# A change to a kernel

A Trainium2 kernel in raw Bass. Each change is traced through the code before it is run; then its result is given, and at the end why.

## The inputs

From the reference program:

~~~python
D_MODEL = 1024
BATCH = 1
SEQ = 1024
DEPTH = 1
DEC_BATCH = 8
DEC_SEQ = 4
PAST_LEN = 8192
PAGE_SIZE = 128
POOL_WIDTH = D_MODEL // 2
POOL_WINDOWS = (2, 4, 8, 16)
N_POOL_GROUPS = len(POOL_WINDOWS)
POOL_GROUP = POOL_WIDTH // N_POOL_GROUPS
POOL_PAD = max(POOL_WINDOWS) - 1
N_HEADS = 8
N_KV_HEADS = 2
HEAD_DIM = 64
GQA_GROUP = N_HEADS // N_KV_HEADS
ATTN_WIDTH = N_HEADS * HEAD_DIM
WINDOW = 128
ATTN_BLOCK = 128
D_FF = 4 * D_MODEL
RMS_EPS = 1e-6
NEG_INF = -1e30
IN_SIZES = (POOL_WIDTH, ATTN_WIDTH, N_KV_HEADS * HEAD_DIM, N_KV_HEADS * HEAD_DIM, D_MODEL, D_MODEL)
IN_SPLITS = tuple(int(s) for s in np.cumsum(IN_SIZES)[:-1])
IN_WIDTH = int(sum(IN_SIZES))
kernel_name = "hybrid_pool_swa_gated_decoder_step"
_drawn_inputs = setup_inputs
def setup_inputs(seed: int = 0) -> dict:
    key = jax.random.key(seed)
    ks = jax.random.split(key, 24)
    f32 = jnp.float32
    nrm = lambda k, shape, s: jax.random.normal(k, shape, f32) * s
    return {
        "x_prompt": nrm(ks[0], (BATCH, SEQ, D_MODEL), 1.0),
        "x_sample": nrm(ks[1], (DEC_BATCH, DEC_SEQ, D_MODEL), 1.0),
        "cache_k": nrm(ks[2], (DEPTH, DEC_BATCH, WINDOW, N_KV_HEADS, HEAD_DIM), 1.0),
        "cache_v": nrm(ks[3], (DEPTH, DEC_BATCH, WINDOW, N_KV_HEADS, HEAD_DIM), 1.0),
        "state_pool": nrm(ks[4], (DEPTH, DEC_BATCH, POOL_PAD, POOL_WIDTH), 1.0),
        "c_prompt": nrm(ks[5], (BATCH, D_MODEL), 1.0),
        "c_sample": nrm(ks[6], (DEC_BATCH, D_MODEL), 1.0),
        "w_ada": nrm(ks[7], (DEPTH, D_MODEL, 6 * D_MODEL), 0.5 * D_MODEL ** -0.5),
        "b_ada": nrm(ks[8], (DEPTH, 6 * D_MODEL), 0.01),
        "norm1_g": 1.0 + nrm(ks[9], (DEPTH, D_MODEL), 0.05),
        "w_in": nrm(ks[10], (DEPTH, D_MODEL, IN_WIDTH), D_MODEL ** -0.5),
        "w_pool": nrm(ks[11], (DEPTH, N_POOL_GROUPS, POOL_GROUP, POOL_GROUP), POOL_GROUP ** -0.5),
        "pool_scale": 1.0 + nrm(ks[12], (DEPTH, POOL_WIDTH), 0.1),
        "attn_sinks": nrm(ks[13], (DEPTH, N_HEADS), 1.0),
        "w_a": nrm(ks[14], (DEPTH, POOL_WIDTH, D_MODEL), POOL_WIDTH ** -0.5),
        "w_b": nrm(ks[15], (DEPTH, ATTN_WIDTH, D_MODEL), ATTN_WIDTH ** -0.5),
        "w_out": nrm(ks[16], (DEPTH, D_MODEL, D_MODEL), D_MODEL ** -0.5),
        "norm2_g": 1.0 + nrm(ks[17], (DEPTH, D_MODEL), 0.05),
        "w_up": nrm(ks[18], (DEPTH, D_MODEL, D_FF), D_MODEL ** -0.5),
        "w_down": nrm(ks[19], (DEPTH, D_FF, D_MODEL), D_FF ** -0.5),
        "final_g": 1.0 + nrm(ks[20], (D_MODEL,), 0.05),
    }
def setup_inputs(seed=0):
    import zlib
    import numpy as np
    out = dict(_drawn_inputs(seed))
    spreads = {}
    factors = {'b_ada': 3.522, 'pool_scale': 3.581, 'attn_sinks': 8.0, 'norm2_g': 2.732}
    for name, (base, spread) in spreads.items():
        noise = np.random.default_rng([zlib.crc32(name.encode()), seed]).standard_normal(out[name].shape)
        drawn = base * np.exp(spread * noise) if base else spread * noise
        out[name] = __import__('jax').numpy.asarray(drawn.astype(out[name].dtype))
    for name, factor in factors.items():
        out[name] = (out[name] * factor).astype(out[name].dtype)
    return out
~~~

## The kernel

This version passes the check below. Parts that the changes do not touch are left out, as marked.

~~~python
import concourse.bass as bass
from concourse import mybir
from contextlib import ExitStack
F32 = mybir.dt.float32
F32R = mybir.dt.float32r
ALU = mybir.AluOpType
ACT = mybir.ActivationFunctionType
AX = mybir.AxisListType
P = 128
D = 1024
DK = D // P
TP = 1024
NB, NT = 8, 4
TS = NB * NT
T = TP + TS
# ... lines 16 to 18 left out
BLK = TP // P
HD, NH, NKV = 64, 8, 2
G = NH // NKV
WIN = 128
DFF = 4 * D
PW = D // 2
NG = 4
PAD = 15
NMOD = 6 * DK
NC = 1 + NB
# ... lines 29 to 33 left out
Z_ROW = (KZ, VZ, 0, 1, 2, 3, 4, 5, 6, 7)
# ... lines 35 to 94 left out
Y = [(tok, 1, r) for tok in range(2) for r in range(3)] + [(tok, 0, r) for tok in range(2) for r in range(3)]
Y_AT = [len(TURNS) - 1 - k for k in (10, 9, 8, 6, 4, 3, 2, 1, 0)]
def unit_dmas(u):
    if 2 <= u < 6:
# ... lines 99 to 105 stand in the diff
H2_T = [(tok, x) for tok in range(2) for x in (T1, T3, T2, T4)]
H2_H = [(0, x) for x in (X11, X12, X22, X21, T1, T2, T3, T4)] + [(1, x) for x in (X11, T1, X22, T3, T2, X21, T4)]
H2_DVE = {2: (("mul", 0, X11), ("mul", 0, X12)), 3: (("mul", 0, X22), ("mul", 0, X21)), 4: (("sum", 0, T1), ("sum", 0, T3)),
          5: (("sum", 0, T2), ("sum", 0, T4)), 6: (("low", 0, X11), ("low", 0, X12)), 7: (("low", 0, X22), ("low", 0, X21))}
# ... lines 110 to 112 left out
H2_ACT = {2: (("shift", 0, X11), ("shift", 0, X12)), 3: (("shift", 0, X22), ("shift", 0, X21)), 5: (("high", 0, X11), ("high", 0, X12)),
          6: (("high", 0, X22), ("high", 0, X21)), 7: (("high", 0, T1),)}
F2_ACT = {0: (("high", 0, T2),), 1: (("high", 0, T3),), 2: (("high", 0, T4),), 3: (("shift", 1, X11),), 4: (("shift", 1, X12), ("shift", 1, X22)),
          5: (("shift", 1, X21),), 6: (("high", 1, X11),), 7: (("high", 1, T1),), 8: (("high", 1, X22),), 9: (("high", 1, T3),), 10: (("high", 1, T2),),
# ... lines 117 to 122 left out
class Chain:
    def __init__(self, eng, sem):
        self.eng, self.sem, self.k = eng, sem, 0
    def step(self, ins):
        self.k += 1
        ins.then_inc(self.sem, 1)
        self.eng.wait_ge(self.sem, self.k)
# ... lines 130 to 137 left out
def hybrid_decoder_step(nc, a, outs):
    y_p, y_s, nk_p, nv_p, npool_p, nk_s, nv_s, npool_s = outs
    ctx = ExitStack()
    with ctx:
        def sem(name):
            return ctx.enter_context(nc.semaphore(name))
# ... lines 144 to 146 left out
        def at(name, offset, shape, dt=F32):
            size = 4
            for s in shape[1:]:
                size *= s
            assert offset % 32 == 0 and offset + size <= arena_bytes, (name, offset, size)
            return nc.alloc_sbuf_tensor_at(name, shape, dt, offset=arena_at + offset)
        ROW = 4 * T
        RA, RB, RC, RD = 0, 8 * ROW, 16 * ROW, 32 * ROW
        RE = RC + 10 * ROW
# ... lines 156 to 169 left out
        mod = small("mod", [P, NMOD, NC])
# ... lines 171 to 178 left out
        smp_t = small("smp_t", [P, DK, NB, NT])
        m_ffn = m
        vec = small("vec", [P, 68])
        gain1 = small("gain1", [P, DK, NC])
        pool_s = small("pool_s", [P, NG, NB, PAD + NT])
        inv_cnt = small("inv_cnt", [P, NG, 16])
        sink_p = small("sink_p", [P, NH])
        sink_s = small("sink_s", [P, NKV])
        mx = small("mx", [P, 2, G])
        nmx = small("nmx", [P, 2, G])
        dsk = small("dsk", [P, 2, G])
        esk = small("esk", [P, 2, G])
        rsum = small("rsum", [P, 2, G])
        rden = small("rden", [P, 2, G])
# ... lines 193 to 196 left out
        R = small("R", [P, T])
        m += ROW
        sq_x = at("sq_x", m_pool + ROW, [P, D])
        win_a = at("win_a", m_pool, [P, TP])
        win_b = at("win_b", m_pool + 4096, [P, TP])
        win_sa = at("win_sa", m_pool + 8192, [P, NB, PAD + NT])
        win_sb = at("win_sb", m_pool + 8192 + 608, [P, NB, PAD + NT])
        poolp_out = at("poolp_out", m_pool + 2048, [P, 512])
        pools_out = at("pools_out", m_pool + 4096, [P, 512])
        pool_tail = at("pool_tail", m_pool + 6144, [P, NG, NB * PAD])
# ... lines 207 to 219 left out
        up_raw = [at(f"up_raw{k}", RR + 2048 * k, [P, 4, P]) for k in range(6)]
        m1_t = at("m1_t", RR + 12288, [P, 2, HB])
        m5_t = at("m5_t", RR + 12288 + 2 * HB4, [P, 2, HB])
        R2 = [at(f"R2{k}", RR + 12288 + 2 * HB4 * k, [P, 2 * HB]) for k in range(2)]
# ... lines 224 to 229 stand in the diff
        a_lo = at("a_lo", RB + 4 * ROW, [P, 4, T], F32R)
        x1 = at("x1", RA, [P, DK, T])
        X_AT = [[RB + 14 * ROW * tok + 2 * ROW * ((x + tok) % 7) for x in range(7)] for tok in range(2)]
        xh = [[at(f"xh{tok}_{x}", X_AT[tok][x], [P, 4, HB], F32R) for x in range(7)] for tok in range(2)]
# ... lines 234 to 247 left out
        x_in = [at(f"x_in{b}", RB + 4096 * b, [P, D]) for b in range(BLK)] + [at("x_in8", RE + 8192, [P, D])]
        xT = at("xT", RC, [P, DK, T])
        z = at("z", RC, [P, 10, T])
# ... lines 251 to 253 left out
        c_row = at("c_row", RE, [P, D])
        c_sil = at("c_sil", RE + 4096, [P, D])
        nrm = at("nrm", RE, [P, 2, TP])
# ... lines 257 to 261 left out
        kc = at("kc", RE, [P, NB, P])
        vc = at("vc", RE + 4096, [P, NB, P])
        bias_s = at("bias_s", RE + 8192, [P, NKV, SK])
        vs_lo = at("vs_lo", RE, [P, NB, P], F32R)
        vs_hi = at("vs_hi", RE + 8192, [P, NB, P], F32R)
        kv_out = at("kv_out", RE + 20480, [P, 512])
        qs_hi = at("qs_hi", RE + 22528, [P, 4, TS], F32R)
        qs_lo = at("qs_lo", RE + 23040, [P, 4, TS], F32R)
        vn_hi = at("vn_hi", RE + 23552, [P, P], F32R)
        vn_lo = at("vn_lo", RE + 24064, [P, P], F32R)
        pr = at("pr", RE, [P, 2, G, 2 * P])
        pT = at("pT", RE + 8192, [P, NKV, 2, G * P])
        d_hi = at("d_hi", RE + 16384, [P, T], F32R)
        d_lo = at("d_lo", RE + 20608, [P, T], F32R)
# ... lines 276 to 283 left out
        k_hi = at("k_hi", RD + 4096, [P, TP], F32R)
        k_lo = at("k_lo", RD + 8192, [P, TP], F32R)
        g_out = at("g_out", RD + 12288, [P, 2, T])
# ... lines 287 to 289 left out
        g_in = at("g_in", RD, [P, 2, 2, T])
# ... lines 291 to 299 left out
        gates_d = nc.dram_tensor("gates_scratch", [8, P, 2, T], F32, kind="Internal").ap()
        ff_d = nc.dram_tensor("ff_scratch", [2, 7, P, 2, 8, HB], F32, kind="Internal").ap()
        xT_d = nc.dram_tensor("xT_scratch", [P, DK, T], F32, kind="Internal").ap()
        ready = [sem(f"ready{b}") for b in range(8)]
        free = [sem(f"free{b}") for b in range(8)]
        w_in = [sem("w_in0"), sem("w_in1")]
        w_hi_done, w_lo_done = sem("w_hi_done"), sem("w_lo_done")
        c_in, v_in, st_in, tab_in = sem("c_in"), sem("v_in"), sem("st_in"), sem("tab_in")
        const_done, c_sig, c_silu, pad_done = sem("const_done"), sem("c_sig"), sem("c_silu"), sem("pad_done")
        x_land = [sem(f"x_land{b}") for b in range(9)]
        x_sq, xt_saved = sem("x_sq"), sem("xt_saved")
# ... lines 311 to 317 stand in the diff
        kv_copied, ks_hi_done, ks_done, qs_done, vs_done = sem("kv_copied"), sem("ks_hi_done"), sem("ks_done"), sem("qs_done"), sem("vs_done")
        ss_nmax, ss_exp, ss_p, pst_hi_done = sem("ss_nmax"), sem("ss_exp"), sem("ss_p"), sem("pst_hi_done")
        qk_hi_done, qk_lo_done = sem("qk_hi_done"), sem("qk_lo_done")
# ... lines 321 to 343 left out
        def cols(t):
            return slice(TC[t], TC[t] + TW[t])
# ... lines 346 to 396 left out
        def _(pe):
# ... lines 398 to 409 left out
            def turn_vectors():
                pe.wait_ge(c_silu, 1)
# ... lines 412 to 422 left out
            def spread(g):
                wait(pe, free[g], take(g, ("R", g)))
                pe.wait_ge(diag_done, g + 1)
                n = 3 if g < 2 else 2
                last = mm(psum[:, g, 0:n * P], ones[:, :], diag1[:, 3 * g:3 * g + n, :], start=True, stop=True)
                if g == 2:
                    last = mm(psum[:, g, n * P:TW[2]], ones[0:TS, :], diag1[0:TS, BLK, 0:TS], start=True, stop=True)
                last.then_inc(ready[g], 1)
            for b in range(BLK + 1):
                rows = P if b < BLK else TS
                pe.wait_ge(x_land[b], 16)
                for hf in range(2):
                    bank = 4 + 2 * (b % 2) + hf
                    wait(pe, free[bank], take(bank, ("x", b, hf)))
                    for q in range(4):
                        j = 4 * hf + q
# ... lines 439 to 442 left out
                if b in (5, 8):
                    spread(b // 3 - 1)
# ... lines 445 to 457 left out
            def pair_rows(p):
                pe.wait_ge(ada_in[p % 2], 32 * (p // 2 + 1))
                ada_rows(("row", p), p % 2)
# ... lines 461 to 468 stand in the diff
                    pair_rows(k // 2 + 1)
                for s in range(2):
                    if k == 0:
# ... lines 472 to 487 stand in the diff
                    if hf == 0:
                        pe.wait_ge(kvc_in, 32)
                    for q in range(4):
                        last = nc.tensor.transpose(psum[:, 3 + hf, q * P:(q + 1) * P], kc[:, 4 * hf + q, :], ident[:, :])
                    last.then_inc(ready[3 + hf], 1)
                wait(pe, free[5], take(5, "kv"))
                for q, (row, c0, n) in enumerate(((KZ, TP - P, P), (VZ, TP - P, P), (KZ, TP, TS), (VZ, TP, TS))):
                    last = nc.tensor.transpose(psum[0:n, 5, q * P:(q + 1) * P], z[:, row, c0:c0 + n], ident[:, :])
                last.then_inc(ready[5], 1)
            def sample_scores(kv):
                h = slice(kv * HD, (kv + 1) * HD)
# ... lines 499 to 504 left out
            def sample_probs(kv):
                pe.wait_ge(ss_p, kv + 1)
                for q, bank in enumerate((4, 5, 3)):
                    wait(pe, free[bank], take(bank, ("st", kv, q)))
                    for c in range(4 * q, min(4 * q + 4, 9)):
                        n = P if c < NB else TS
                        last = nc.tensor.transpose(psum[0:n, bank, (c % 4) * P:(c % 4 + 1) * P], ps[:, kv, c * P:c * P + n], ident[:, :])
                    last.then_inc(ready[bank], 1)
            def sample_weigh(kv):
# ... lines 514 to 517 left out
                for c in range(NB):
                    mm3(psum[:, 6, 0:P], vs_hi[:, c, :], vs_lo[:, c, :], pst_hi[:, c, :], pst_lo[:, c, :], c == 0, False)
                mm3(psum[:, 6, 0:P], vn_hi[0:TS, :], vn_lo[0:TS, :], pst_hi[0:TS, NB, :], pst_lo[0:TS, NB, :], False, True).then_inc(ready[6], 1)
# ... lines 521 to 525 left out
            for u in range(2, N_Z):
                for t in range(3):
                    i = 3 * (u - 2) + t
                    if i - 1 in REST_AT:
                        rest_turn(REST_AT[i - 1])
                    if i in REST_AT:
# ... lines 532 to 727 left out
        def _(act):
# ... lines 729 to 733 left out
            def freed(name):
                bank, n = turn[name]
                act.wait_ge(free[bank], n + 1)
            def f(t):
                return t.bitcast(F32)
# ... lines 739 to 748 left out
                fn(weights(u)[0][:, 0:(NG if u == W_P else DK), :], w_raw[u % 2][:, 0:(NG if u == W_P else DK), :], ACT.Copy).then_inc(w_hi_done, 1)
            act.dma_start(c_row[0:1, :], a["c_prompt"]).then_inc(c_in, 16)
            act.dma_start(c_row[1:NC, :], a["c_sample"]).then_inc(c_in, 16)
# ... lines 752 to 761 stand in the diff
                act.wait_ge(const_done, 4)
                cv_free = there("cv")
                fn(c_pad[:, :, 0:NC], psum[:, 3, 0:P].rearrange("p (j c) -> p j c", c=16)[:, :, 0:NC], ACT.Copy).then_inc(pad_done, 1)
                fn(vec[:, :], psum[:, 3, P:P + 68], ACT.Copy).then_inc(cv_free, 1)
                state_free = there("state")
                fn(pool_s[:, :, :, 0:PAD], psum[:, 2, 0:480].rearrange("p (g b r) -> p g b r", g=NG, b=NB), ACT.Copy).then_inc(state_free, 1)
            def x_copy(b):
                n = P if b < BLK else TS
                for hf in range(2):
                    done = there(("x", b, hf))
                    fn(xT[:, 4 * hf:4 * hf + 4, b * P:b * P + n], psum[:, 4 + 2 * (b % 2) + hf, :].rearrange("p (j c) -> p j c", c=P)[:, :, 0:n], ACT.Copy).then_inc(done, 1)
            def r_copy(g):
                done = there(("R", g))
                fn(R[:, cols(g)], psum[:, g, 0:TW[g]], ACT.Copy).then_inc(done, 1)
# ... lines 776 to 782 left out
                if b == 4:
                    vector_copies()
            r_copy(0)
# ... lines 786 to 810 stand in the diff
                act.wait_ge(ss_nmax, kv + 1)
                fn(ps[:, kv, :], ps[:, kv, :], ACT.Exp, bias=nmx[:, kv, 0:1], accum_out=rsum[:, kv, 0:1])
                fn(esk[:, kv, 0:1], dsk[:, kv, 0:1], ACT.Exp).then_inc(ss_exp, 1)
            for u in range(2, N_Z):
# ... lines 815 to 819 left out
                for t in range(3):
                    i = 3 * (u - 2) + t
                    if i in REST_AT:
                        n = REST_AT[i]
                        row_copy(("rest", n), n % 2, ("rturned", n - 2) if n >= 2 else ("turned", 2 + n))
                    if i == 12:
                        there(("kc", 0))
                        there(("kc", 1))
                        fn(ks_hi[:, 0:NB * WIN].rearrange("p (b k) -> p b k", b=2), psum[:, 3:5, :], ACT.Copy).then_inc(ks_hi_done, 1)
                        fn(ks_hi[:, NB * WIN:SK], z[:, KZ, TP:T], ACT.Copy).then_inc(ks_hi_done, 1)
                        done = there("kv")
                        fn(kv_out[:, 0:256], psum[:, 5, 0:256], ACT.Copy).then_inc(kv_copied, 1)
                        fn(kv_out[0:TS, 256:512], psum[0:TS, 5, 256:512], ACT.Copy).then_inc(done, 1)
                    if i in (16, 18):
                        sample_exp((i - 16) // 2)
                    if i in (19, 21):
# ... lines 836 to 840 left out
                        fn(pst_hi[:, 0:NB, :].rearrange("p (b k) c -> p b (k c)", b=2), psum[:, 4:6, :], ACT.Copy).then_inc(pst_hi_done, 1)
                        there(("st", kv, 2))
                        fn(pst_hi[0:TS, NB, :], psum[0:TS, 3, 0:P], ACT.Copy).then_inc(pst_hi_done, 1)
                    if i in (20, 22):
                        kv = (i - 20) // 2
                        done = there(("so", kv))
                        h = slice(kv * HD, (kv + 1) * HD)
                        fn(z[h, Q0:Q0 + G, TP:T], psum[h, 6, 0:P].rearrange("p (c t) -> p c t", c=G), ACT.Copy).then_inc(done, 1)
# ... lines 849 to 866 left out
            for i in range(BLK):
# ... lines 868 to 877 left out
                if 1 <= i < 5:
                    for t in range(3):
                        done = there(("pool", i - 1, t))
                        fn(z[:, U0 + i - 1, cols(t)], psum[:, t, 0:TW[t]], ACT.Identity, scale=vec[:, NMOD + 2 * DK + i - 1:NMOD + 2 * DK + i]).then_inc(done, 1)
# ... lines 882 to 890 left out
                fn(z[:, Q0:Q0 + G, i * P:(i + 1) * P], psum[:, 7, :].rearrange("p (c t) -> p c t", c=G), ACT.Copy).then_inc(done, 1)
                gate_copy(i, 1, 2)
                if i == 5:
# ... lines 894 to 896 left out
                    fn(pools_out[0:NB * PAD, :], psum[0:NB * PAD, 4, :], ACT.Copy).then_inc(done, 1)
# ... lines 898 to 947 left out
            def block_hi(n):
# ... lines 949 to 956 left out
                fn(operand(n)[0][:, :, :], place[:, 0:k, :], ACT.Copy, scale=-1.0 if STEPS[n][0] != "plain" and STEPS[n][2] == 6 else 1.0).then_inc(b_hi_done, 1)
# ... lines 958 to 1054 left out
        def _(dve):
            tt, ts_, stt = nc.vector.tensor_tensor, nc.vector.tensor_scalar, nc.vector.scalar_tensor_tensor
            ch = Chain(dve, dve_c)
            def f(t):
                return t.bitcast(F32)
# ... lines 1060 to 1063 left out
            def freed(name):
                bank, n = turn[name]
                dve.wait_ge(free[bank], n + 1)
            def split_lo(u):
                whi, wlo = weights(u)
# ... lines 1069 to 1076 stand in the diff
                wait(dve, x_sq, b)
                nc.vector.tensor_tensor_reduce(out=sq_x[0:n, :], in0=x_in[b][0:n, :], in1=x_in[b][0:n, :], scale=1.0, scalar=0.0,
                                               op0=ALU.mult, op1=ALU.add, accum_out=ssq[0:n, b:b + 1]).then_inc(x_sq, 1)
            def mean(g):
                n = 3 if g < 2 else 2
                dve.wait_ge(x_sq, 3 * g + 3)
                last = ts_(rms[:, 3 * g:3 * g + n], ssq[:, 3 * g:3 * g + n], 1.0 / D, EPS, ALU.mult, ALU.add)
                if g == 2:
                    last = ts_(rms[0:TS, BLK:BLK + 1], ssq[0:TS, BLK:BLK + 1], 1.0 / D, EPS, ALU.mult, ALU.add)
                last.then_inc(ms_done, 1)
            def diagonal(g, d, c0, done):
                n = 3 if g < 2 else 2
                last = tt(d[:, c0:c0 + n, :], ident[:, :].unsqueeze(1).to_broadcast([P, n, P]), ssq[:, 3 * g:3 * g + n].unsqueeze(2).to_broadcast([P, n, P]), ALU.mult)
                if g == 2:
                    last = tt(d[0:TS, c0 + 2, 0:TS], ident[0:TS, 0:TS], ssq[0:TS, BLK:BLK + 1].to_broadcast([TS, TS]), ALU.mult)
                last.then_inc(done, 1)
# ... lines 1093 to 1098 stand in the diff
                    dve.wait_ge(rms_done, b // 3)
                    diagonal(b // 3 - 1, diag1, 3 * (b // 3 - 1), diag_done)
            dve.wait_ge(rms_done, 3)
            diagonal(2, diag1, 6, diag_done)
            def pair_add(p):
                done = there(("turned", p))
                by_kind, add = mod[:, :, :].rearrange("p (a j) c -> p a j c", j=DK), vec[:, 0:NMOD].rearrange("p (a j) -> p a j", j=DK)
                js = slice(2 * p, 2 * p + 2)
                tt(by_kind[:, 0:2, js, :], psum[:, 7, 0:P].rearrange("p (a j c) -> p a j c", a=2, j=2)[:, :, :, 0:NC],
                   add[:, 0:2, js].unsqueeze(3).to_broadcast([P, 2, 2, NC]), ALU.add).then_inc(done, 1)
                dve.wait_ge(done, turn["turned", p][1] + 1)
                stt(gain1[:, js, :], mod[:, DK + 2 * p:DK + 2 * p + 2, :], 1.0, vec[:, NMOD + 2 * p:NMOD + 2 * p + 2].unsqueeze(2).to_broadcast([P, 2, NC]), ALU.add, ALU.mult)\
                    .then_inc(gain_done, 1)
                dve.wait_ge(gain_done, p + 1)
            def rest_add(n):
                done = there(("rturned", n))
# ... lines 1115 to 1143 stand in the diff
                w = 2 << g
                u = z[:, U0 + g, :]
                for t in range(3):
                    freed(("z", 6 + g, t))
                us = u[:, TP:T].rearrange("p (b t) -> p b t", t=NT)
                ch.step(nc.vector.tensor_copy(pool_last[:, g, :], u[:, TP - PAD:TP]))
                ch.step(nc.vector.tensor_copy(pool_s[:, g, :, PAD:PAD + NT], us))
                cur, cur_s, lag = u[:, 0:TP], pool_s[:, g, :, :], 1
                bufs, bufs_s = [win_a, win_b], [win_sa, win_sb]
                while lag < w:
# ... lines 1154 to 1156 left out
                    tt(new[:, lag:TP], cur[:, lag:TP], cur[:, 0:TP - lag], ALU.add)
                    nc.vector.tensor_copy(new[:, 0:lag], cur[:, 0:lag])
                    ch.step(tt(new_s[:, :, 2 * lag - 1:], cur_s[:, :, 2 * lag - 1:], cur_s[:, :, lag - 1:PAD + NT - lag], ALU.add))
                    cur, cur_s, lag = new, new_s, 2 * lag
                ch.step(tt(cur[:, 0:16], cur[:, 0:16], inv_cnt[:, g, :], ALU.mult))
                tt(u[:, 0:16], cur[:, 0:16], u[:, 0:16], ALU.subtract)
                stt(u[:, 16:TP], cur[:, 16:TP], 1.0 / w, u[:, 16:TP], ALU.mult, ALU.subtract)
                stt(us, cur_s[:, :, PAD:PAD + NT], 1.0 / w, us, ALU.mult, ALU.subtract).then_inc(pool_done, 1)
                dve.wait_ge(pool_done, g + 1)
            def sample_soft(kv):
                for t in range(3):
                    done = there(("ss", kv, t))
                    bank, n = turn["ss", kv, t]
                    stt(ps[:, kv, cols(t)], psum[:, bank, 0:TW[t]], SCALE, bias_s[:, kv, cols(t)], ALU.mult, ALU.add).then_inc(done, 1)
                for t in range(3):
                    freed(("ss", kv, t))
                ch.step(nc.vector.tensor_reduce(mx[:, kv, 0:1], ps[:, kv, :], AX.X, ALU.max))
                ch.step(tt(mx[:, kv, 0:1], mx[:, kv, 0:1], sink_s[:, kv:kv + 1], ALU.max))
                ts_(nmx[:, kv, 0:1], mx[:, kv, 0:1], -1.0, None, ALU.mult)
                tt(dsk[:, kv, 0:1], sink_s[:, kv:kv + 1], mx[:, kv, 0:1], ALU.subtract).then_inc(ss_nmax, 1)
            def sample_norm(kv):
                dve.wait_ge(ss_exp, kv + 1)
                ch.step(tt(rden[:, kv, 0:1], rsum[:, kv, 0:1], esk[:, kv, 0:1], ALU.add))
                ch.step(nc.vector.reciprocal(rden[:, kv, 0:1], rden[:, kv, 0:1]))
                ts_(ps[:, kv, :], ps[:, kv, :], rden[:, kv, 0:1], None, ALU.mult).then_inc(ss_p, 1)
            def sample_probs_lo(kv):
                dve.wait_ge(pst_hi_done, 2 * kv + 2)
                done4, done5, done3 = (free[turn["st", kv, q][0]] for q in range(3))
                tt(pst_lo[:, 0:4, :].rearrange("p k c -> p (k c)"), psum[:, 4, :], f(pst_hi[:, 0:4, :]).rearrange("p k c -> p (k c)"), ALU.subtract).then_inc(done4, 1)
                tt(pst_lo[:, 4:8, :].rearrange("p k c -> p (k c)"), psum[:, 5, :], f(pst_hi[:, 4:8, :]).rearrange("p k c -> p (k c)"), ALU.subtract).then_inc(done5, 1)
                tt(pst_lo[0:TS, NB, :], psum[0:TS, 3, 0:P], f(pst_hi[0:TS, NB, :]), ALU.subtract).then_inc(done3, 1)
            dve.wait_ge(tab_in, 16 * 6)
            for u in range(2, N_Z):
                for t in range(3):
# ... lines 1191 to 1193 left out
                    if i == 12:
                        dve.wait_ge(ks_hi_done, 2)
                        for hf in range(2):
                            done = free[turn["kc", hf][0]]
                            tt(ks_lo[:, 512 * hf:512 * hf + 512], psum[:, 3 + hf, :], f(ks_hi[:, 512 * hf:512 * hf + 512]), ALU.subtract).then_inc(done, 1)
                        tt(ks_lo[:, NB * WIN:SK], z[:, KZ, TP:T], f(ks_hi[:, NB * WIN:SK]), ALU.subtract).then_inc(ks_done, 1)
# ... lines 1200 to 1212 left out
            stt(gain2[:, :, :], mod[:, 4 * DK:5 * DK, :], 1.0, vec[:, NMOD + DK:NMOD + 2 * DK].unsqueeze(2).to_broadcast([P, DK, NC]), ALU.add, ALU.mult).then_inc(gain_done, 1)
            def qk_low(i):
# ... lines 1215 to 1219 left out
                tt(k_lo[:, blk], z[:, KZ, blk], f(k_hi[:, blk]), ALU.subtract).then_inc(qk_lo_done, 1)
            def soft_a(i, kv):
# ... lines 1222 to 1224 left out
                for hf in range(2):
                    s_all = psum[:, b0 + hf, :].rearrange("p (c k) -> p c k", k=256)
                    stt(pr[:, kv, 2 * hf:2 * hf + 2, k0:256], s_all[:, :, k0:256], SCALE, bias_p[:, G * kv + 2 * hf:G * kv + 2 * hf + 2, k0:256], ALU.mult, ALU.add).then_inc(dones[hf], 1)
# ... lines 1228 to 1232 left out
                tt(dsk[:, kv, :], sink_p[:, G * kv:G * kv + G], mx[:, kv, :], ALU.subtract).then_inc(nmax_done, 1)
            def soft_b(i, kv):
# ... lines 1235 to 1238 left out
                tt(pr[:, kv, :, k0:256], pr[:, kv, :, k0:256], rden[:, kv, :].unsqueeze(2).to_broadcast([P, G, 256 - k0]), ALU.mult).then_inc(p_done, 1)
            qk_low(0)
            dve.wait_ge(bp_in, 16)
            for i in range(BLK):
# ... lines 1243 to 1253 left out
                if i < 4:
                    dve.wait_ge(d_hi_done, i + 1)
                    tt(d_lo[:, :], z[:, U0 + i, :], f(d_hi[:, :]), ALU.subtract).then_inc(d_lo_done, 1)
                if i == 2:
                    nc.vector.tensor_copy(pool_tail[:, :, :].rearrange("p g (b r) -> p g b r", b=NB), pool_s[:, :, :, NT:PAD + NT]).then_inc(tail_done, 1)
            for k in range(8):
                dve.wait_ge(s_hi_done, k + 1)
                src, hi, lo = (z[:, U0 + k, :], a_hi[:, k, :], a_lo[:, k, :]) if k < 4 else (z[:, Q0 + k - 4, :], o_hi[:, k - 4, :], o_lo[:, k - 4, :])
                tt(lo, src, f(hi), ALU.subtract).then_inc(s_lo_done, 1)
# ... lines 1263 to 1267 left out
            for j in range(N_AB):
                split_lo(W_AB + j + 1)
                dve.wait_ge(sig_done, j + 1)
                for t in range(3):
                    done = there(("ab", j, 1, t))
                    wait(dve, mg_lo_done, 3 * j + t - 2)
                    tt(mt[:, 1, t, 0:TW[t]], psum[:, 3 + t, 0:TW[t]], g_in[:, j % 2, 1, cols(t)], ALU.mult).then_inc(done, 1)
                    done = there(("ab", j, 0, t))
                    tt(mt[:, 0, t, 0:TW[t]], psum[:, t, 0:TW[t]], g_in[:, j % 2, 0, cols(t)], ALU.mult).then_inc(done, 1)
# ... lines 1277 to 1279 left out
            def add_gated(tok, j, n, res):
# ... lines 1281 to 1288 left out
                stt(x1[:, j, c0:c0 + w], psum[:, bank, 0:w], gt[:, 0:1], res[:, 0:w], ALU.mult, ALU.add).then_inc(done, 1)
            def mean2(tok):
                done = there(("ss2", tok))
                ts_(rms[0:SB, 0:6], psum[0:SB, 6, 0:6], 1.0 / D, EPS, ALU.mult, ALU.add).then_inc(done, 1)
# ... lines 1293 to 1295 left out
                tt(diag2[0:SB, :, :], ident[0:SB, 0:SB].unsqueeze(1).to_broadcast([SB, 6, SB]), ssq[0:SB, 0:6].unsqueeze(2).to_broadcast([SB, 6, SB]), ALU.mult).then_inc(diag2_done, 1)
            def h2_dve(what, tok, x):
                r = xr[tok]
                if what == "mul":
# ... lines 1300 to 1304 left out
                    tt(r[x][:, :, 0:w], x1[:, j:j + 4, c0:c0 + w], R2[tok][:, HB * n:HB * n + w].unsqueeze(1).to_broadcast([P, 4, w]), ALU.mult).then_inc(n2_mul, 1)
                elif what == "sum":
# ... lines 1307 to 1314 left out
                    tt(r[x][:, :, :], r[a][:, :, :], r[b][:, :, :], ALU.subtract).then_inc(n2_t, 1)
                else:
                    dve.wait_ge(n2_hi, H2_H.index((tok, x)) + 1)
                    tt(xl[tok][x][:, :, :], r[x][:, :, :], f(xh[tok][x][:, :, :]), ALU.subtract).then_inc(h2_done, 1)
# ... lines 1319 to 1342 left out
            def block_lo(n):
# ... lines 1344 to 1346 left out
                if STEPS[n][0] != "plain" and STEPS[n][2] == 6:
                    stt(lo[:, :, :], place, -1.0, f(hi[:, :, :]), ALU.mult, ALU.subtract).then_inc(b_lo_done, 1)
                else:
                    tt(lo[:, :, :], place, f(hi[:, :, :]), ALU.subtract).then_inc(b_lo_done, 1)
# ... lines 1351 to 1414 left out
            def down_product(n, g, i, q, ts):
# ... lines 1416 to 1418 left out
                wait(dve, dve_c, ch.k)
# ... lines 1420 to 1455 left out
            def d_low(kk, k):
                tok, ks = k // 2, slice(4 * (k % 2), 4 * (k % 2) + 4)
                dve.wait_ge(dh_done, 4 * kk + k + 1)
                tt(dl[kk % 2][tok][:, ks, :], dr[kk % 2][tok][:, ks, :], f(dh[kk % 2][tok][:, ks, :]), ALU.subtract).then_inc(dl_done, 1)
            def y_rms(y):
                dve.wait_ge(yss_done, y + 1)
                ts_(fin_r[0:SB, y % 4, :], fin_ss[0:SB, y % 4, :], 1.0 / D, EPS, ALU.mult, ALU.add).then_inc(yms_done, 1)
            def y_block(y):
# ... lines 1464 to 1470 left out
                stt(y_out[y % 4][0:SB, 512:1024], psum[0:SB, bank + 1, :], fin_ss[0:SB, y % 4, :], fin_g[0:SB, 512:1024], ALU.mult, ALU.mult).then_inc(free[bank], 1)
# ... lines 1472 to 1512 left out
        def _(pool):
            tt = nc.gpsimd.tensor_tensor
            cp = nc.gpsimd.tensor_copy
            ch = Chain(pool, pool_c)
            def f(t):
                return t.bitcast(F32)
# ... lines 1519 to 1521 left out
            def freed(name):
                bank, n = turn[name]
                pool.wait_ge(free[bank], n + 1)
            ch.step(nc.gpsimd.memset(ident[:, :], 0.0))
# ... lines 1526 to 1531 left out
            def powers(g, done):
                n = 3 if g < 2 else 2
                last = tt(ssq[:, 3 * g:3 * g + n], rms[:, 3 * g:3 * g + n], half[:, 0:n], ALU.pow)
                if g == 2:
                    last = tt(ssq[0:TS, BLK:BLK + 1], rms[0:TS, BLK:BLK + 1], half[0:TS, 0:1], ALU.pow)
                last.then_inc(done, 1)
# ... lines 1538 to 1559 stand in the diff
            freed("kv")
            ch.step(cp(vn_hi[0:TS, :], kv_out[0:TS, 3 * P:4 * P]))
            tt(vn_lo[0:TS, :], kv_out[0:TS, 3 * P:4 * P], f(vn_hi[0:TS, :]), ALU.subtract)
            for t in range(3):
                freed(("ss", 1, t))
            pool.wait_ge(kvc_in, 32)
            ch.step(cp(vs_hi[:, :, :], vc[:, :, :]))
            tt(vs_lo[:, :, :], vc[:, :, :], f(vs_hi[:, :, :]), ALU.subtract).then_inc(vs_done, 1)
            for i in range(BLK):
                blk = slice(i * P, (i + 1) * P)
# ... lines 1570 to 1572 left out
                cp(q_hi[:, :, :], z[:, Q0:Q0 + G, blk])
                cp(k_hi[:, blk], z[:, KZ, blk]).then_inc(qk_hi_done, 1)
# ... lines 1575 to 1581 left out
            def h2_samples():
                g = gain2[:, :, 1:NC].unsqueeze(3).to_broadcast([P, DK, NB, NT])
                flat = smp_t[:, :, :, :].rearrange("p j b t -> p j (b t)")
                for n in range(2):
                    freed(("R2", 1, n))
                ch.step(tt(smp_t[:, :, :, :], x1[:, :, TP:T].rearrange("p j (b t) -> p j b t", t=NT), g, ALU.mult))
                ch.step(tt(flat, flat, R2[1][:, 2 * HB - TS:2 * HB].unsqueeze(1).to_broadcast([P, DK, TS]), ALU.mult))
                ch.step(tt(smp_t[:, :, :, :], smp_t[:, :, :, :], mod[:, 3 * DK:4 * DK, 1:NC].unsqueeze(3).to_broadcast([P, DK, NB, NT]), ALU.add))
                cp(xr[1][X12][:, :, HB - TS:HB], flat[:, 0:4, :])
                ch.step(cp(xr[1][X22][:, :, HB - TS:HB], flat[:, 4:8, :]))
# ... lines 1592 to 1596 left out
            for tok in range(2):
                for j in range(DK):
                    for n in range(2):
# ... lines 1600 to 1602 left out
                        b = slice(HB * n, HB * n + HB)
                        if j == 0:
                            if tok and n == 0:
                                there(("ss2", 0))
                            cp(acc2[:, b], sq_t[:, m % 2, :]).then_inc(acc_done, 1)
# ... lines 1608 to 1613 left out
            def t_sum(v, x):
# ... lines 1615 to 1622 left out
                tt(st[:, x][:, sl, :], a[:, sl, :], b[:, sl, :], ALU.subtract).then_inc(t_done, 1)
# ... lines 1624 to 1638 left out
        def _(sp):
# ... lines 1640 to 1642 left out
            def freed(name):
                bank, n = turn[name]
                sp.wait_ge(free[bank], n + 1)
            def f(t):
                return t.bitcast(F32)
# ... lines 1648 to 1650 left out
            def whole(u, src):
                sp.dma_start(w_raw[u % 2][:, :, :], src.rearrange("(k p) c -> p k c", p=P)).then_inc(w_in[u % 2], 16)
            def load_unit(u):
                raw, done = w_raw[u % 2], w_in[u % 2]
                wait(sp, w_lo_done, u - 1)
                if u in z_col:
                    whole(u, w_in_d[:, z_col[u]:z_col[u] + P])
                elif u < N_Z:
                    src = w_in_d[:, PW:PW + NH * HD].rearrange("(k p) (v g c) -> p k v g c", p=P, v=NKV, g=G)[:, :, :, u - 2, :]
                    sp.dma_start(raw[:, :, 0:HD], src[:, :, 0, :]).then_inc(done, 16)
                    sp.dma_start(raw[:, :, HD:P], src[:, :, 1, :]).then_inc(done, 16)
                elif u == W_P:
                    sp.dma_start(raw[:, 0:NG, :], a["w_pool"][0].rearrange("g c d -> c g d")).then_inc(done, 16)
                elif u < W_AB:
                    i, which = (u - W_G) // 2, (u - W_G) % 2
                    whole(u, w_in_d[:, z0 + which * D + i * P:z0 + which * D + (i + 1) * P])
                elif u < W_O:
                    c = slice((u - W_AB) * P, (u - W_AB + 1) * P)
                    sp.dma_start(raw[:, 0:4, :], a["w_a"][0][:, c].rearrange("(k p) c -> p k c", p=P)).then_inc(done, 16)
                    w_b = a["w_b"][0][:, c].rearrange("(v g p) c -> v p g c", v=NKV, g=G)
                    for v in range(NKV):
                        sp.dma_start(raw[v * HD:(v + 1) * HD, 4:8, :], w_b[v]).then_inc(done, 16)
                else:
                    j = (u - W_O) % DK
                    whole(u, a["w_out"][0][:, j * P:(j + 1) * P])
            def ada_cols(c):
                return a["w_ada"][0][:, c].rearrange("(k p) c -> p k c", p=P)
            def load_pair(p):
                if p >= 2:
                    there(("row", p - 2))
                for kind in range(2):
                    sp.dma_start(ada_p[p % 2][:, :, kind * 2 * P:(kind + 1) * 2 * P], ada_cols(slice(kind * D + 2 * p * P, kind * D + (2 * p + 2) * P))).then_inc(ada_in[p % 2], 16)
            def load_rest(n):
                before = [m for m in range(n) if REST_SLOT[m] == REST_SLOT[n]]
                there(("rest", before[-1]) if before else ("row", 2 + n))
                sp.dma_start(ada_p[REST_SLOT[n]][:, :, :], ada_cols(slice(2 * D + 4 * n * P, 2 * D + (4 * n + 4) * P))).then_inc(ada_rest[REST_SLOT[n]], 16)
            for b in range(9):
                src = a["x_prompt"][0, b * P:(b + 1) * P, :] if b < BLK else a["x_sample"].rearrange("b t d -> (b t) d")
                sp.dma_start(x_in[b][0:(P if b < BLK else TS), :], src).then_inc(x_land[b], 16)
            load_pair(0)
            load_unit(0)
            load_unit(1)
# ... lines 1693 to 1717 stand in the diff
            load_rest(7)
            for cache, new in ((a["cache_k"], nk_s), (a["cache_v"], nv_s)):
                sp.dma_start(new[0, :, 0:WIN - NT].rearrange("b w h d -> b w (h d)"),
                             cache[0, :, NT:WIN].rearrange("b w h d -> b w (h d)")).then_inc(sent, 16)
# ... lines 1722 to 1724 left out
            for new, c in ((nk_s, 2 * P), (nv_s, 3 * P)):
                for b in range(NB):
                    sp.dma_start(new[0, b, WIN - NT:WIN].rearrange("w h d -> w (h d)"), kv_out[b * NT:(b + 1) * NT, c:c + P]).then_inc(sent_kv, 16)
            load_unit(W_P)
            load_unit(W_G)
            there(("so", 1))
            sp.dma_start(bias_p[:, :, :], a["alibi_prompt"]).then_inc(bp_in, 16)
            load_unit(W_G + 1)
            for i in range(BLK):
                for which in range(2):
                    u = W_G + 2 * i + which
                    load_unit(u + 2)
# ... lines 1737 to 1739 left out
                if i == 6:
# ... lines 1741 to 1743 left out
                    sp.dma_start(npool_s[0].rearrange("b r c -> (b r) c"), pools_out[0:NB * PAD, :]).then_inc(sent, 16)
# ... lines 1745 to 1756 left out
            for j in range(2, N_AB):
                load_unit(W_AB + j)
                gates_back(j)
            load_unit(W_O)
            load_unit(W_O + 1)
            def load_res(m):
# ... lines 1763 to 1765 left out
                sp.dma_start(x_res[:, m % 4, :], xT_d[:, j, blk(tok, n)]).then_inc(xr_in[m % 4], 16)
# ... lines 1767 to 1817 left out
            for e, (n, ts) in enumerate(TURNS):
# ... lines 1819 to 1841 left out
                if n == DOWN[1, 0, 0]:
                    sp.dma_start(fin_g[:, :], a["final_g"].partition_broadcast(P)).then_inc(fg_in, 16)
            for y in range(12):
# ... lines 1845 to 1849 left out
                else:
                    sp.dma_start(y_p[0, c0:TP, :], y_out[y % 4][0:TP - c0, :]).then_inc(y_sent[y % 4], 16)
                    sp.dma_start(y_s.rearrange("b t d -> (b t) d"), y_out[y % 4][TP - c0:SB, :]).then_inc(y_sent[y % 4], 16)
# ... lines 1853 to 1893 left out
~~~

## The check

Each version is built for the chip and then run in the instruction-level simulator with its race detector on. The run must end, and the outputs must be finite and agree with the reference within bounds. A version can fail by a data race, a semaphore race, a deadlock, NaN or inf, wrong values, a read of memory that it has not written, or a refusal by the build. The simulator fills memory that was never written with NaN and refuses most reads of bytes that still belong to an earlier tile.

## Change 1, to the kernel above

~~~diff
--- before.py
+++ after.py
@@ -99,7 +99,7 @@
         return 2
     return 3 if W_AB <= u < W_O else 1
 REST_SLOT = (0, 1, 0, 1, 0, 1, 1, 1)
-REST_AT = {2: 0, 4: 1, 6: 2, 8: 3, 10: 4, 12: 5, 15: 6, 18: 7}
+REST_AT = {2: 0, 4: 1, 6: 2, 8: 3, 10: 4, 14: 5, 17: 6, 19: 7}
 def rest_landed(n):
     return 16 * REST_SLOT[:n + 1].count(REST_SLOT[n])
 H2_X = [(tok, x) for tok in range(2) for x in (X11, X12, X22, X21)]
@@ -224,6 +224,7 @@
         ys = smp_t
         h_hi = at("h_hi", RA, [P, DK, T], F32R)
         h_lo = at("h_lo", RB, [P, DK, T], F32R)
+        xn = at("xn", RB, [P, DK, T])
         o_hi = at("o_hi", RA, [P, 4, T], F32R)
         o_lo = at("o_lo", RA + 4 * ROW, [P, 4, T], F32R)
         a_hi = at("a_hi", RB, [P, 4, T], F32R)
@@ -311,7 +312,7 @@
         ms_done, rms_done, diag_done = sem("ms_done"), sem("rms_done"), sem("diag_done")
         ada_in = [sem(f"ada_in{s}") for s in range(2)]
         ada_rest = [sem(f"ada_rest{s}") for s in range(2)]
-        gain_done = sem("gain_done")
+        gain_done, xn_done = sem("gain_done"), sem("xn_done")
         n_tmp, n_hi, h_done, hs_done = sem("n_tmp"), sem("n_hi"), sem("h_done"), sem("hs_done")
         kvc_in, bs_in, bp_in, sent, sent_kv = sem("kvc_in"), sem("bs_in"), sem("bp_in"), sem("sent"), sem("sent_kv")
         pool_done, tail_done = sem("pool_done"), sem("tail_done")
@@ -461,8 +462,8 @@
             def pair_turn(p):
                 ada_turn(("turned", p), p % 2, ("row", p))
             pe.wait_ge(pad_done, 1)
+            spread(2)
             pair_rows(0)
-            spread(2)
             pair_turn(0)
             for k in range(DK):
                 if k in (1, 2, 4):
@@ -472,16 +473,17 @@
                         pe.wait_ge(w_lo_done, s + 1)
                     if s == 0:
                         pe.wait_ge(h_done, k + 1)
-                        pe.wait_ge(hs_done, k // 2 + 1)
                     for t in range(3):
+                        if s == 0 and t == 2:
+                            pe.wait_ge(hs_done, k // 2 + 1)
                         if k == 0:
                             wait(pe, free[3 * s + t], take(3 * s + t, ("z", s, t)))
                         last = mm3(psum[:, 3 * s + t, 0:TW[t]], weights(s)[0][:, k, :], weights(s)[1][:, k, :], h_hi[:, k, cols(t)], h_lo[:, k, cols(t)], k == 0, k == DK - 1)
                         if k == DK - 1:
                             last.then_inc(ready[3 * s + t], 1)
+                        if (s, t) == (0, 0) and k in (1, 2, 4):
+                            pair_turn(k // 2 + 1)
                     last_of[s] = ("z", s, 2)
-                    if s == 0 and k in (1, 2, 4):
-                        pair_turn(k // 2 + 1)
             def sample_turns():
                 for hf in range(2):
                     wait(pe, free[3 + hf], take(3 + hf, ("kc", hf)))
@@ -752,10 +754,6 @@
             for r0, n, name in ((0, NMOD, "b_ada"), (NMOD, DK, "norm1_g"), (NMOD + DK, DK, "norm2_g"), (NMOD + 2 * DK, NG, "pool_scale")):
                 act.dma_start(v_row[r0:r0 + n, :], a[name].rearrange("o (j p) -> (o j) p", p=P)).then_inc(v_in, 16)
             act.dma_start(s_row[0:NB * PAD, :], a["state_pool"][0].rearrange("b r c -> (b r) c")).then_inc(st_in, 16)
-            act.dma_start(sink_p[:, :], a["attn_sinks"][0].partition_broadcast(P)).then_inc(tab_in, 16)
-            for g in range(G):
-                act.dma_start(sink_s[g * TS:(g + 1) * TS, :], a["attn_sinks"][0].rearrange("(v g) -> g v", g=G)[g].partition_broadcast(TS), allow_slow_non_contiguous=True).then_inc(tab_in, 16)
-            act.dma_start(inv_cnt[:, :, :].rearrange("p g c -> p (g c)"), a["inv_count"].partition_broadcast(P)).then_inc(tab_in, 16)
             act.wait_ge(c_in, 32)
             fn(c_sil[0:NC, :], c_row[0:NC, :], ACT.Sigmoid).then_inc(c_sig, 1)
             def vector_copies():
@@ -786,25 +784,31 @@
             for b in range(6, 9):
                 x_copy(b)
             r_copy(1)
+            r_copy(2)
+            act.dma_start(sink_p[:, :], a["attn_sinks"][0].partition_broadcast(P)).then_inc(tab_in, 16)
+            for g in range(G):
+                act.dma_start(sink_s[g * TS:(g + 1) * TS, :], a["attn_sinks"][0].rearrange("(v g) -> g v", g=G)[g].partition_broadcast(TS), allow_slow_non_contiguous=True).then_inc(tab_in, 16)
+            act.dma_start(inv_cnt[:, :, :].rearrange("p g c -> p (g c)"), a["inv_count"].partition_broadcast(P)).then_inc(tab_in, 16)
             row_copy(("row", 0), 0, None)
-            r_copy(2)
             split_hi(0)
             for k in range(DK):
                 if k in (2, 3, 5):
                     p = (k + 1) // 2 if k > 2 else 1
                     row_copy(("row", p), p % 2, ("turned", p - 2) if p >= 2 else None)
-                act.wait_ge(n_tmp, k + 1)
-                fn(h_hi[:, k, 0:TP], nrm[:, k % 2, :], ACT.Identity, bias=mod[:, k, 0:1]).then_inc(n_hi, 1)
+                act.wait_ge(xn_done, k + 1)
+                act.wait_ge(gain_done, k // 2 + 1)
+                fn(h_hi[:, k, 0:TP], xn[:, k, 0:TP], ACT.Identity, scale=gain1[:, k, 0:1], bias=mod[:, k, 0:1]).then_inc(n_hi, 1)
                 if k == 0:
                     split_hi(1)
             split_hi(2)
             def z_copy(u, t):
                 done = there(("z", u, t))
+                if u >= 2:
+                    act.wait_ge(xt_saved, 16 * (Z_ROW[u] + 1))
                 fn(z[:, Z_ROW[u], cols(t)], psum[:, turn["z", u, t][0], 0:TW[t]], ACT.Copy).then_inc(done, 1)
             for u in range(2):
                 for t in range(3):
                     z_copy(u, t)
-            act.wait_ge(xt_saved, 16)
             act.wait_ge(hs_done, DK // 2)
             act.wait_ge(h_done, DK)
             def sample_exp(kv):
@@ -1069,8 +1073,6 @@
                 k = NG if u == W_P else DK
                 dve.wait_ge(w_hi_done, u + 1)
                 tt(wlo[:, 0:k, :], w_raw[u % 2][:, 0:k, :], f(whi[:, 0:k, :]), ALU.subtract).then_inc(w_lo_done, 1)
-            dve.wait_ge(c_sig, 1)
-            tt(c_sil[0:NC, :], c_sil[0:NC, :], c_row[0:NC, :], ALU.mult).then_inc(c_silu, 1)
             def square(b):
                 n = P if b < BLK else TS
                 dve.wait_ge(x_land[b], 16)
@@ -1093,6 +1095,9 @@
             dve.wait_ge(const_done, 4)
             for b in range(9):
                 square(b)
+                if b == 0:
+                    dve.wait_ge(c_sig, 1)
+                    tt(c_sil[0:NC, :], c_sil[0:NC, :], c_row[0:NC, :], ALU.mult).then_inc(c_silu, 1)
                 if b % 3 == 2:
                     mean(b // 3)
                 if b in (4, 7):
@@ -1115,29 +1120,47 @@
                 c = slice(2 * DK + 4 * n, 2 * DK + 4 * n + 4)
                 tt(mod[:, c, :], psum[:, 7, 0:P].rearrange("p (q c) -> p q c", q=4)[:, :, 0:NC], vec[:, c].unsqueeze(2).to_broadcast([P, 4, NC]), ALU.add).then_inc(done, 1)
                 dve.wait_ge(done, turn["rturned", n][1] + 1)
+            def by_token(j):
+                tt(xn[:, j, :], xT[:, j, :], R[:, :], ALU.mult).then_inc(xn_done, 1)
             def norm(j):
                 wait(dve, h_done, j - 1)
-                stt(nrm[:, j % 2, :], xT[:, j, 0:TP], gain1[:, j, 0:1], R[:, 0:TP], ALU.mult, ALU.mult).then_inc(n_tmp, 1)
+                dve.wait_ge(xn_done, j + 1)
+                ts_(nrm[:, j % 2, :], xn[:, j, 0:TP], gain1[:, j, 0:1], mod[:, j, 0:1], ALU.mult, ALU.add).then_inc(n_tmp, 1)
             def norm_lo(j):
+                dve.wait_ge(n_tmp, j + 1)
                 dve.wait_ge(n_hi, j + 1)
-                stt(h_lo[:, j, 0:TP], nrm[:, j % 2, :], mod[:, j, 0:1], f(h_hi[:, j, 0:TP]), ALU.add, ALU.subtract).then_inc(h_done, 1)
+                tt(h_lo[:, j, 0:TP], nrm[:, j % 2, :], f(h_hi[:, j, 0:TP]), ALU.subtract).then_inc(h_done, 1)
+            def norm_samples(p):
+                j = slice(2 * p, 2 * p + 2)
+                dve.wait_ge(xn_done, 2 * p + 2)
+                smp, flat = smp_t[:, j, :, :], smp_t[:, j, :, :].rearrange("p j b t -> p j (b t)")
+                ch.step(tt(smp, xn[:, j, TP:T].rearrange("p j (b t) -> p j b t", t=NT), gain1[:, j, 1:NC].unsqueeze(3).to_broadcast([P, 2, NB, NT]), ALU.mult))
+                ch.step(tt(smp, smp, mod[:, j, 1:NC].unsqueeze(3).to_broadcast([P, 2, NB, NT]), ALU.add))
+                ch.step(nc.vector.tensor_copy(h_hi[:, j, TP:T], flat))
+                tt(h_lo[:, j, TP:T], flat, f(h_hi[:, j, TP:T]), ALU.subtract).then_inc(hs_done, 1)
             for hf in range(2):
                 freed(("x", 7, hf))
                 freed(("x", 8, hf))
             for g in range(3):
                 freed(("R", g))
+            for j in range(3):
+                by_token(j)
             pair_add(0)
             norm(0)
             split_lo(0)
             norm_lo(0)
+            norm_samples(0)
+            norm(1)
             split_lo(1)
-            norm(1)
             norm_lo(1)
+            for j in range(3, DK):
+                by_token(j)
             for p in range(1, DK // 2):
                 pair_add(p)
                 norm(2 * p)
                 norm(2 * p + 1)
                 norm_lo(2 * p)
+                norm_samples(p)
                 norm_lo(2 * p + 1)
             split_lo(2)
             def pool_group(g):
@@ -1538,22 +1561,6 @@
             for g in range(3):
                 pool.wait_ge(ms_done, g + 1)
                 powers(g, rms_done)
-            def norm_samples(src, gain, dst_hi, dst_lo, shift, j0, j1, done):
-                def v(t):
-                    return t.rearrange("p j (b t) -> p j b t", t=NT)
-                j, n = slice(j0, j1), j1 - j0
-                smp, flat = smp_t[:, j, :, :], smp_t[:, j, :, :].rearrange("p j b t -> p j (b t)")
-                ch.step(tt(smp, v(src[:, j, TP:T]), gain[:, j, 1:NC].unsqueeze(3).to_broadcast([P, n, NB, NT]), ALU.mult))
-                ch.step(tt(flat, flat, R[:, TP:T].unsqueeze(1).to_broadcast([P, n, TS]), ALU.mult))
-                ch.step(tt(smp, smp, mod[:, shift + j0:shift + j1, 1:NC].unsqueeze(3).to_broadcast([P, n, NB, NT]), ALU.add))
-                ch.step(cp(dst_hi[:, j, TP:T], flat))
-                tt(dst_lo[:, j, TP:T], flat, f(dst_hi[:, j, TP:T]), ALU.subtract).then_inc(done, 1)
-            freed(("R", 2))
-            for hf in range(2):
-                freed(("x", 8, hf))
-            for p in range(DK // 2):
-                pool.wait_ge(gain_done, p + 1)
-                norm_samples(xT, gain1, h_hi, h_lo, 0, 2 * p, 2 * p + 2, hs_done)
             freed(("z", 5, 2))
             ch.step(cp(qs_hi[:, :, :], z[:, Q0:Q0 + G, TP:T]))
             tt(qs_lo[:, :, :], z[:, Q0:Q0 + G, TP:T], f(qs_hi[:, :, :]), ALU.subtract).then_inc(qs_done, 1)
@@ -1693,25 +1700,34 @@
             for p in range(1, 4):
                 load_pair(p)
             load_unit(2)
+            load_unit(3)
+            def save_row(j):
+                sp.dma_start(xT_d[:, j, :], xT[:, j, :]).then_inc(xt_saved, 16)
             for hf in range(2):
                 freed(("x", 7, hf))
                 freed(("x", 8, hf))
-            load_unit(3)
-            sp.dma_start(xT_d, xT[:, :, :]).then_inc(xt_saved, 16)
+            save_row(0)
             load_rest(0)
+            save_row(1)
+            load_rest(1)
+            save_row(2)
             load_unit(4)
-            load_rest(1)
+            load_rest(2)
+            save_row(3)
             load_unit(5)
-            load_rest(2)
+            load_rest(3)
+            save_row(4)
             load_unit(6)
-            load_rest(3)
             load_rest(4)
-            load_unit(7)
-            load_rest(5)
+            save_row(5)
             sp.wait_ge(h_done, DK)
             sp.dma_start(kc[:, :, :], a["cache_k"][0].rearrange("b w h d -> w b (h d)")).then_inc(kvc_in, 16)
             sp.dma_start(vc[:, :, :], a["cache_v"][0].rearrange("b w h d -> w b (h d)")).then_inc(kvc_in, 16)
             sp.dma_start(bias_s[:, :, :], a["alibi_sample"]).then_inc(bs_in, 16)
+            load_unit(7)
+            save_row(6)
+            load_rest(5)
+            save_row(7)
             load_unit(8)
             load_rest(6)
             load_unit(9)
~~~

### Trace

1. Hunks in order.
 - `REST_AT`: the last three rest rows move to i = 14, 17, 19 (bank 6, `ada_p` slots).
 - `xn` is new at `RB`, `[P, DK, T]`, the same bytes as `h_lo`.
 - New semaphore `xn_done`.
 - PE: `spread(2)` goes before `pair_rows(0)`; the `hs_done` wait moves to t == 2; `pair_turn` goes inside the t loop.
 - ACT: six table DMAs (`tab_in`) move after `r_copy(2)`; `h_hi` is now made from `xn`; `z_copy` waits `xt_saved` per row, and the single wait for 16 goes.
 - DVE: the `c_sil` product moves behind `square(0)`; `by_token` is added, `norm` and `norm_lo` are rewritten, and `norm_samples` is added.
 - Pool: its `norm_samples` is removed with its waits.
 - SP: one save of `xT` becomes eight `save_row(j)` DMAs, interleaved with loads.

2. Does `xn` overwrite live bytes? `x_in[b]` sits at `RB + 4096*b` for b = 0..7, the first 32768 of the 33792 bytes of `xn`. DVE's squares precede `by_token` on its queue and reach it through `x_sq`, `rms_done` and R. PE's transposes finish before ACT's copies, and DVE waits `freed(("x", 7, hf))`, `freed(("x", 8, hf))` and all three R turns. `x_in8` is at `RE + 8192`, outside. Closed.

3. Does `h_lo` destroy an `xn` row too early? Row j, columns 0:TP, is read by DVE `norm(j)` and by ACT's `fn(h_hi[:, k, 0:TP], xn[:, k, 0:TP], ...)`. `norm_lo(j)` waits `n_tmp` j+1 and `n_hi` j+1 before its write. For j = 0 these are 1 and 1; for j = 7, 8 and 8. Sample columns TP:T are read by the first `ch.step` of `norm_samples(p)`, and `h_lo[:, j, TP:T]` is written three steps later. `norm_samples(0)` precedes `norm(1)`, but the columns are disjoint. Closed by the `n_tmp` and `n_hi` waits, and for the sample columns by the `ch.step` waits.

4. Is `nrm` reused safely? ACT no longer reads it. `norm(j)` waits `h_done` >= j-1, so `norm_lo(j-2)` has finished with slot j%2. SP loads `kc` over those bytes only after `h_done` 8. Its earlier tenants `c_row` and `c_sil` are finished before `pad_done`, which PE awaits ahead of `spread(2)`, and DVE waits for R turn 2. Closed.

5. Are the operands legal and defined? `ts_` takes two `[P, 1]` fp32 scalars, which share a dtype as the Trainium skill's VectorE page requires. ACT's `gain1` and `mod` reads wait `gain_done` k//2+1; `pair_add` raises it after waiting for the `mod` write. The algebra `(x*R)*gain + shift` is unchanged. `hs_done` still reaches 4 from four calls.

6. Can the k loop deadlock? For k = 0: `by_token` 0..2, `pair_add(0)`, `norm(0)`, then ACT needs `xn_done` 1 and `gain_done` 1. PE's t == 2 wait for `hs_done` 1 is met by `norm_samples(0)`. For k = 1: ACT needs `xn_done` 2, already met; `split_lo(1)` needs ACT's `split_hi(1)`, which follows k = 0. PE then issues `pair_rows(1)`, ACT copies it at its k = 2, and `pair_turn(1)` feeds `pair_add(1)`. For k = 4: `h_done` 5 comes from `norm_lo(4)`, and `hs_done` 3 from `norm_samples(2)` right after it. PE's `pair_rows(3)` precedes that wait and serves ACT's k = 5. For k = 7: `hs_done` 4 comes before `norm_lo(7)`. No cycle.

7. Do the moved DMAs starve a wait? `tab_in` still gets 1 + 4 + 1 = 6 DMAs, awaited in full as `16 * 6`. On SP, `save_row(5)` follows `load_rest(4)`, which needs rest 2 (i = 6), before u = 7. `save_row(7)` follows `load_rest(5)`, which needs rest 3 (i = 8), before u = 9. `load_rest(6)` needs rest 5 (i = 14) and serves i = 17; `load_rest(7)` needs rest 6 and serves i = 19. The exact placement of PE's and DVE's rest work around the sample turns is left out in part; the printed lines show no cycle.

8. What orders `z` against the saves of `xT`? Both start at `RC`, so z row r is xT row r. `Z_ROW` gives u = 2 row 0, u = 9 row 7. ACT has `act.wait_ge(xt_saved, 16 * (Z_ROW[u] + 1))`: 16 for u = 2, 80 for u = 6, 128 for u = 9. SP has `sp.dma_start(xT_d[:, j, :], xT[:, j, :]).then_inc(xt_saved, 16)` for j = 0..7, all on one semaphore.

9. Does a value of 16 mean that row 0 is saved? Between `save_row(0)` and `save_row(1)` SP runs only `load_rest(0)`, whose wait is `there(("row", 2))`, concerning `ada_p`. `save_row(2)` follows `load_rest(1)`, waiting on row 3. Neither waits on `xt_saved`, so saves 0, 1 and 2 may be in flight together. No SP wait before `save_row(1)` depends on save 0 being complete.

10. Could the shared queue supply the order? The Trainium skill's DMA page says completion is not FIFO per issuing engine: up to 16 engines each post +1, and two DMAs in flight on one semaphore can satisfy a wait for the first before it has landed. A `[128, 1056]` row uses 16 engines. With 15 increments from row 0 and one from row 1 the value is 16, while one engine of row 0 may still be reading. ACT's u = 2 wait is then met by a different set of increments. The same holds for 32 onward whenever a later save is in flight; only 128 is unambiguous, being the whole total.

11. Do other waits repair it? ACT's `hs_done` and `h_done` waits cover compute reads of `xT`, not the SP reads. The removed `act.wait_ge(xt_saved, 16)` had one DMA behind it, so 16 was a full count. By contrast `x_land[b]` is one semaphore per DMA, and `ada_in` reuse waits for the previous consumer. `load_unit(4)` waits `w_lo_done`, which also carries nothing from `xt_saved`. The suspicion stands.

12. Later use of `xT_d`: the u = 9 copy waits 128, so the whole scratch is landed by then. That part is sound.

13. Weighing. The `xn`/`h_lo` alias, the norm loop and the SP order close. The partial counts on `xt_saved` do not: a wait for 16 can be met by increments of several unordered DMAs. The ambiguity is in the program order itself, independent of timing. An overwritten `xT` row in the scratch would be its consequence, so a semaphore race is the first report to expect. The remaining doubt is whether the detector treats saves of one queue as ordered.

Verdict before the run: it fails with a semaphore race (chance of passing: 24 in 100).

### Result

The version failed with a semaphore race.

~~~text
SemaphoreRace: Activation (I-11051) waits for semaphore $138 xt_saved >= 16, which can be met by SP (I-16501) (incremented it to 16) and also by SP (I-16507) (incremented it to 48): on hardware the wait may pass after either.
~~~

## Trying a fix

Steps 9 and 10 found it: Activation's wait is `xt_saved` >= 16 for row 0, and SP's increments to 16 and to 48 are unordered `save_row` DMAs. Each save must be issued only after the earlier ones have landed; waiting inside `save_row` covers every row without further semaphores.

~~~diff
--- before.py
+++ after.py
@@ -1703,4 +1703,5 @@
             load_unit(3)
             def save_row(j):
+                wait(sp, xt_saved, 16 * j)
                 sp.dma_start(xT_d[:, j, :], xT[:, j, :]).then_inc(xt_saved, 16)
             for hf in range(2):
~~~

With the added wait, save j starts only after 16 * j increments, the whole total of its predecessors. Every increment beyond an ACT threshold is then ordered after the increments that this threshold counts, and the final total stays 128. Each new wait needs only DMAs already issued on SP, so it adds no cycle. The main risk is a hidden fault in the moved rest turns or in left-out lines. Chance of passing: 84 in 100.

The patched version passed the check.

The pass confirms that waiting in `save_row` removes the reported race; the patched version was not run on a chip. It cures the fault but orders more than needed. "Each save must be issued only after the earlier ones have landed" is too strong: a semaphore per row would also do. The patch gives up overlap among the saves, and SP also holds back the loads and waits that follow each new wait.

## Why change 1 failed

The deciding rule, from the Trainium skill's DMA page, is that the engines of a DMA finish independently, so a count means "landed" only if no later DMA can contribute to it. Before the change one DMA saved all of `xT`, so 16 was its whole total.

A chip could be harmed, by that page: ACT's write of z row 0 may reach `xT` row 0 while SP still reads it, spoiling `xT_d`. Not run on a chip.

The trace in hindsight. The forecast before the first run was right. Steps 8 to 10 decided it. Step 10 illustrated the race with rows 0 and 1, while step 9 had already put saves 0, 1 and 2 in flight together. Step 4's claim that `c_row` and `c_sil` finish before `pad_done` rests on left-out lines, and step 7 says that part of the rest work is left out. The result settles step 13's doubt: for this wait the detector does not take the increments of these saves, all on one queue, as ordered. The patched version's pass supports the closures of steps 2 to 7 in the simulator.

To carry over. When one DMA is split into several that share its semaphore, check every wait for less than the full total. Each DMA that such a wait does not count must be issued after that wait has passed, or after the DMAs that the wait counts have landed; otherwise it needs another semaphore.
